# Reordered output-projection products in the feed-forward stages, with separate waits for the high and low halves of the hidden activations

A Trainium2 kernel in raw Bass, reviewed for correctness before it was run.

## The reference

~~~python
import math
import jax, jax.numpy as jnp
from jax import lax
import numpy as np
D_MODEL = 1024
BATCH = 1
SEQ = 256
DEPTH = 2
MIX_A = 512
SGU_GROUPS = 4
SGU_DG = MIX_A // SGU_GROUPS
CHUNK = 128
N_Q_HEADS = 8
N_KV_HEADS = 2
HEAD_DIM = 64
GQ = N_Q_HEADS // N_KV_HEADS
MIX_B = N_Q_HEADS * HEAD_DIM
MIX_WIDTH = MIX_A + MIX_B
WINDOW = 128
BLOCK = 128
N_BUCKETS = 32
MAX_DISTANCE = 128
D_FF = 2816
IN_COLS = 2 * MIX_A + MIX_B + 2 * N_KV_HEADS * HEAD_DIM
EPS = 1e-6
NEG_INF = -1e30
kernel_name = "hybrid_sgu_swa_macaron_encoder"
def _rmsnorm(x, g):
    x32 = x.astype(jnp.float32)
    inv = lax.rsqrt(jnp.mean(x32 * x32, axis=-1, keepdims=True) + EPS)
    return (x32 * inv).astype(x.dtype) * g
def _swiglu(h, w_in, w_out):
    gu = h @ w_in
    gate, up = jnp.split(gu, 2, axis=-1)
    return (jax.nn.silu(gate) * up) @ w_out
def _t5_bucket(rel):
    nb = N_BUCKETS // 2
    ret = (rel > 0).astype(np.int32) * nb
    n = np.abs(rel)
    max_exact = nb // 2
    large = max_exact + (np.log(np.maximum(n, 1).astype(np.float32) / max_exact)
                         / math.log(MAX_DISTANCE / max_exact) * (nb - max_exact)).astype(np.int32)
    large = np.minimum(large, nb - 1)
    return ret + np.where(n < max_exact, n, large).astype(np.int32)
def _spatial_gating(a_proj, norm_g, w_s, b_s):
    B, S, _ = a_proj.shape
    z = jax.nn.gelu(a_proj)
    u, v = jnp.split(z, 2, axis=-1)
    v = _rmsnorm(v.reshape(B, S, SGU_GROUPS, SGU_DG), norm_g.reshape(SGU_GROUPS, SGU_DG))
    vc = v.reshape(B, S // CHUNK, CHUNK, SGU_GROUPS, SGU_DG)
    s = jnp.einsum('gpq,bcqgd->bcpgd', w_s, vc) + b_s.T[:, :, None]
    return u * s.reshape(B, S, MIX_A)
def _windowed_gqa(q, k, v, q_g, k_g, sink, rel_bias):
    B, S, _ = q.shape
    nB = S // BLOCK
    q = _rmsnorm(q.reshape(B, S, N_Q_HEADS, HEAD_DIM), q_g)
    k = _rmsnorm(k.reshape(B, S, N_KV_HEADS, HEAD_DIM), k_g)
    v = v.reshape(B, S, N_KV_HEADS, HEAD_DIM)
    pad = ((0, 0), (BLOCK, BLOCK), (0, 0), (0, 0))
    kp = jnp.pad(k, pad).reshape(B, nB + 2, BLOCK, N_KV_HEADS, HEAD_DIM)
    vp = jnp.pad(v, pad).reshape(B, nB + 2, BLOCK, N_KV_HEADS, HEAD_DIM)
    kw = jnp.concatenate([kp[:, :-2], kp[:, 1:-1], kp[:, 2:]], axis=2)
    vw = jnp.concatenate([vp[:, :-2], vp[:, 1:-1], vp[:, 2:]], axis=2)
    qb = q.reshape(B, nB, BLOCK, N_KV_HEADS, GQ, HEAD_DIM)
    s = jnp.einsum('bnqhgd,bnkhd->bnhgqk', qb, kw).astype(jnp.float32) * (HEAD_DIM ** -0.5)
    rel = np.arange(3 * BLOCK)[None, :] - BLOCK - np.arange(BLOCK)[:, None]
    bias = rel_bias[_t5_bucket(rel)]
    bias = jnp.transpose(bias, (2, 0, 1)).reshape(N_KV_HEADS, GQ, BLOCK, 3 * BLOCK).astype(jnp.float32)
    key_pos = np.arange(nB)[:, None] * BLOCK + np.arange(3 * BLOCK)[None, :] - BLOCK
    valid = (np.abs(rel) <= WINDOW)[None] & ((key_pos >= 0) & (key_pos < S))[:, None, :]
    s = jnp.where(jnp.asarray(valid)[None, :, None, None], s + bias, NEG_INF)
    sink_l = sink.astype(jnp.float32).reshape(N_KV_HEADS, GQ)[None, None, :, :, None, None]
    m = jnp.maximum(jnp.max(s, axis=-1, keepdims=True), sink_l)
    p = jnp.exp(s - m)
    p = p / (jnp.sum(p, axis=-1, keepdims=True) + jnp.exp(sink_l - m))
    o = jnp.einsum('bnhgqk,bnkhd->bnqhgd', p.astype(vw.dtype), vw)
    return o.reshape(B, S, MIX_B)
def setup_inputs(seed: int = 0) -> dict:
    key = jax.random.key(seed)
    ks = jax.random.split(key, 20)
    f = jnp.float32
    nrm = lambda k, shape, scale: jax.random.normal(k, shape, f) * scale
    gain = lambda k, shape: 1.0 + 0.05 * jax.random.normal(k, shape, f)
    return {
        "x": jax.random.normal(ks[0], (BATCH, SEQ, D_MODEL), f),
        "ffn1_norm": gain(ks[1], (DEPTH, D_MODEL)),
        "ffn1_w_in": nrm(ks[2], (DEPTH, D_MODEL, 2 * D_FF), D_MODEL ** -0.5),
        "ffn1_w_out": nrm(ks[3], (DEPTH, D_FF, D_MODEL), D_FF ** -0.5),
        "mix_norm": gain(ks[4], (DEPTH, D_MODEL)),
        "w_mix_in": nrm(ks[5], (DEPTH, D_MODEL, IN_COLS), D_MODEL ** -0.5),
        "sgu_norm": gain(ks[6], (DEPTH, MIX_A)),
        "sgu_w": nrm(ks[7], (DEPTH, SGU_GROUPS, CHUNK, CHUNK), 0.5 * CHUNK ** -0.5),
        "sgu_b": gain(ks[8], (DEPTH, SGU_GROUPS, CHUNK)),
        "q_norm": gain(ks[9], (DEPTH, HEAD_DIM)),
        "k_norm": gain(ks[10], (DEPTH, HEAD_DIM)),
        "sink": nrm(ks[11], (DEPTH, N_Q_HEADS), 0.5),
        "rel_bias": nrm(ks[12], (N_BUCKETS, N_Q_HEADS), 0.5),
        "w_mix_out": nrm(ks[13], (DEPTH, MIX_WIDTH, D_MODEL), MIX_WIDTH ** -0.5),
        "ffn2_norm": gain(ks[14], (DEPTH, D_MODEL)),
        "ffn2_w_in": nrm(ks[15], (DEPTH, D_MODEL, 2 * D_FF), D_MODEL ** -0.5),
        "ffn2_w_out": nrm(ks[16], (DEPTH, D_FF, D_MODEL), D_FF ** -0.5),
    }
def reference(x, ffn1_norm, ffn1_w_in, ffn1_w_out, mix_norm, w_mix_in, sgu_norm, sgu_w, sgu_b,
              q_norm, k_norm, sink, rel_bias, w_mix_out, ffn2_norm, ffn2_w_in, ffn2_w_out):
    for l in range(DEPTH):
        x = x + 0.5 * _swiglu(_rmsnorm(x, ffn1_norm[l]), ffn1_w_in[l], ffn1_w_out[l])
        h = _rmsnorm(x, mix_norm[l])
        p = h @ w_mix_in[l]
        a_proj = p[..., :2 * MIX_A]
        q = p[..., 2 * MIX_A:2 * MIX_A + MIX_B]
        kv_w = N_KV_HEADS * HEAD_DIM
        k = p[..., 2 * MIX_A + MIX_B:2 * MIX_A + MIX_B + kv_w]
        v = p[..., 2 * MIX_A + MIX_B + kv_w:]
        out_a = _spatial_gating(a_proj, sgu_norm[l], sgu_w[l], sgu_b[l])
        out_b = _windowed_gqa(q, k, v, q_norm[l], k_norm[l], sink[l], rel_bias)
        x = x + jnp.concatenate([out_a, out_b], axis=-1) @ w_mix_out[l]
        x = x + 0.5 * _swiglu(_rmsnorm(x, ffn2_norm[l]), ffn2_w_in[l], ffn2_w_out[l])
    return x
_drawn_inputs = setup_inputs
def setup_inputs(seed=0):
    import zlib
    import numpy as np
    out = dict(_drawn_inputs(seed))
    spreads = {}
    factors = {'sgu_norm': 3.929, 'q_norm': 8.0, 'k_norm': 8.0, 'sink': 8.0}
    for name, (base, spread) in spreads.items():
        noise = np.random.default_rng([zlib.crc32(name.encode()), seed]).standard_normal(out[name].shape)
        drawn = base * np.exp(spread * noise) if base else spread * noise
        out[name] = __import__('jax').numpy.asarray(drawn.astype(out[name].dtype))
    for name, factor in factors.items():
        out[name] = (out[name] * factor).astype(out[name].dtype)
    return out
~~~

## The kernel before

This version passed the check below.

Parts that the change does not touch are left out, as marked.

~~~python
from contextlib import ExitStack
import numpy as np
import concourse.bass as bass
from concourse import mybir
F32 = mybir.dt.float32
F32R = mybir.dt.float32r
BF16 = mybir.dt.bfloat16
ACT = mybir.ActivationFunctionType
ALU = mybir.AluOpType
AX_X = mybir.AxisListType.X
P = 128
EPS = 1e-6
NEG_INF = -1e30
WINDOW = 128
N_BUCKETS = 32
MAX_DISTANCE = 128
SLOTS = 5
RAW = 5
UNIT = 2048
FC = 256
OUT_TILES = (4, 6, 0, 2)
QUADS = (3, 7)
SINGLES = (0, 1, 2, 5, 6, 9, 10)
TERMS = ("B11", "T1", "T2", "T3", "B22", "B21", "T4")
MIX = ("KV", "Q0", "Q1", "V0", "V1", "U0", "U1", "M0", "M1", "M2", "M3")
LAYERS = 2
def quad_of(c):
    return {3: 3, 4: 3, 7: 7, 8: 7}.get(c)
def stage_made(s):
# ... lines 30 to 55 left out
MADE, USED = whole(stage_made), whole(stage_used)
NTH_MADE = {u: i for i, u in enumerate(MADE)}
NTH_USED = {u: i for i, u in enumerate(USED)}
# ... lines 59 to 62 left out
LAST_READ = {"B11": "T4", "B12": "T3", "B21": "T4", "B22": "B22"}
# ... lines 64 to 76 left out
RAW_SLOT, RAW_BEFORE, RAW_COUNT = places()
RAW_OF = {"B11": "B11", "B21": "B21", "B22": "B22", "T1": "B11", "T2": "B11", "T4": "B11", "T3": "B12"}
HT_SLOT = {0: 0, 1: 1, 2: 0, 5: 1, 3: 0, 4: 1, 6: 0, 9: 1, 7: 0, 8: 1, 10: 0}
HT_BEFORE = {5: 1, 6: 3, 9: 4, 3: 5, 7: 9}
def raw_of(u):
    return RAW_SLOT[u if u[1] != "sum" else (u[0], "sum", u[2], RAW_OF[u[3]])]
def slot_of(u):
    return NTH_MADE[u] % SLOTS
def n_made(u):
# ... lines 86 to 88 left out
def counts(of_stage):
    return {(s, *e): i + 1 for i, (s, e) in enumerate((s, e) for s in range(2 * LAYERS) for e in of_stage(s))}
def by_trip(s, c):
    return c != 10 and (c > 0 or s > 0)
def both(cs):
    return [(c, t) for c in cs for t in range(2)]
SILU_ORDER = counts(lambda s: both((0, 1, 2, 5, 3, 6, 9, 7, 10)))
H_ORDER = SILU_ORDER
HT_ORDER = H_ORDER
HT_PSUM_ORDER = counts(lambda s: [(c, t) for c in (0, 10) if not by_trip(s, c) for t in range(2)])
TRIP_ORDER = counts(lambda s: [(c,) for c in (0, 1, 2, 5, 3, 6, 9, 7) if by_trip(s, c)])
TRIP_B_ORDER = counts(lambda s: [(c,) for c in QUADS])
GU_ORDER = counts(lambda s: [(c,) for c in SINGLES])
ADD_ORDER = counts(lambda s: [(c, n) for c in QUADS for n in ("T1", "T3", "T2", "T4")])
SNAP_ORDER = counts(lambda s: [(c, n) for c in QUADS for n in ("s1", "s2", "s3")])
SUM_ORDER = counts(lambda s: [(c, n) for c in QUADS for n in ("up1", "up0", "gate0")])
# ... lines 105 to 128 left out
FILLS = ["k0", "k1", "q0", "q1", "p0a", "p0b", "p1a", "p1b", "p2a", "p2b", "p3a", "p3b"]
ROW_HALVES = (slice(0, 64), slice(64, 128))
BY_ACT = [n for n in FILLS if not n.endswith("b")]
BY_DVE = [n for n in FILLS if n.endswith("b") or n[0] in "kq"]
PROJ = ["KV", "Q", "V", "U"]
TAKEN = ["KV0", "KV1", "Q0", "Q1", "V0", "V1", "U0", "U1"]
NORMED = ["K0", "K1", "Q0", "Q1", "V0", "V1"]
def encoder(nc, x, ffn1_norm, ffn1_w_in, ffn1_w_out, mix_norm, w_mix_in, sgu_norm, sgu_w, sgu_b,
            q_norm, k_norm, sink, rel_bias, w_mix_out, ffn2_norm, ffn2_w_in, ffn2_w_out, out):
    _, S, D = x.shape
    DEPTH = ffn1_w_in.shape[0]
    DFF = ffn1_w_out.shape[1]
    NCH = DFF // FC
    MIX_A = sgu_norm.shape[1]
    NG = sgu_w.shape[1]
    HD = q_norm.shape[1]
    NH = sink.shape[1]
    KT = D // P
# ... lines 147 to 153 left out
    RELS = 2 * S - 1
    COPIES = 16
    x_rows = nc.dram_tensor("x_rows", (2, P, D // 2), F32, kind="Internal").ap()
    h_rows = nc.dram_tensor("h_rows", (2, P, 2 * FC), F32, kind="Internal").ap()
    g_rows = nc.dram_tensor("g_rows", (P, 2 * FC), F32, kind="Internal").ap()
    a_rows = nc.dram_tensor("a_rows", (DEPTH, 2, P, MIX_A), F32, kind="Internal").ap()
    bias_rows = nc.dram_tensor("bias_rows", (NH, COPIES, RELS), F32, kind="Internal").ap()
    with ExitStack() as ctx:
        def sb(name, shape, dt=F32):
            return ctx.enter_context(nc.sbuf_tensor(name, shape, dt))
        def bank(name):
            return ctx.enter_context(nc.psum_tensor(name, [P, 512], F32))
        def sem(name):
            return ctx.enter_context(nc.semaphore(name))
# ... lines 168 to 207 left out
        NROW = 60
# ... lines 209 to 211 left out
        G_Q, G_K, G_B = 3 * KT, 3 * KT + 1, 3 * KT + 2
# ... lines 213 to 225 left out
        U = [bank("U0"), bank("U1")]
        TR = [bank("TR0"), bank("TR1")]
        BANKS = {0: U, 1: TR, 2: U, 5: U, 6: [U[1], TR[1]], 9: [U[1], TR[1]], 10: [TR[1], U[0]]}
        QUAD_BANKS = {3: (TR[0], U[0], TR[1]), 7: (TR[0], U[1], U[0])}
        acc = [[bank("C0"), bank("C1")], [bank("D0"), bank("D1")]]
        C0, C1 = acc[0]
        PROJ_BANK = {"KV0": U[0], "KV1": U[1], "Q0": C0, "Q1": C1, "V0": U[0], "V1": U[1],
                     "U0": acc[1][0], "U1": U[0]}
        PV, SG = acc[1][1], U[1]
        HT = {0: [C1, acc[1][1]], 10: [TR[0], U[1]]}
# ... lines 236 to 339 left out
        def _(sp):
# ... lines 341 to 361 left out
            def load_first(L, u, parts=(0, 1)):
# ... lines 363 to 366 left out
                for part in parts:
                    done, ks = (first_loaded[u], unit_loaded[RAW_SLOT[unit]])[part], slice(2 * part, 2 * part + 2)
                    for g in range(2):
                        sp.dma_start(d[:, ks, g, :], w_in[0][L, :, 4 * u + 2 * part:4 * u + 2 * part + 2,
# ... lines 371 to 405 left out
            def load_h(s, c):
                n = TRIP_ORDER[s, c]
                sp.wait_ge(h_stored, 16 * n)
                if n > 1:
                    sp.wait_ge(hT_lo_done, n_h_rest(n - 1))
                for g in range(4):
                    src = bass.AP(h_rows.tensor, TRIP_ORDER[s, c] % 2 * P * 2 * FC + g * P, [[2 * FC, 32], [32 * 2 * FC, 4], [1, P]])
# ... lines 413 to 531 left out
            for t, half in ((0, 0), (0, 1), (1, 0)):
                sp.wait_ge(x_new, n_x_new(DEPTH - 1, 2, t, half))
                cols = slice(half * 512, (half + 1) * 512)
                sp.dma_start(out_tiles[t][:, cols], xs[:, t, cols]).then_inc(stored, 16)
            sp.wait_ge(x_new, n_x_new(DEPTH - 1, 2, 1, 1))
# ... lines 537 to 609 left out
        def _(act):
            def hi_of(u, cols=slice(0, UNIT)):
                if slot_before(u) is not None:
                    act.wait_ge(units_used, slot_before(u))
                return act.activation(w_hi[:, slot_of(u), cols], raw[:, raw_of(u), cols], ACT.Copy)
            def split(u):
                r, n = landed(u)
# ... lines 617 to 625 left out
            def split_first(L, p):
                u = (2 * L, "in", 0, p)
                act.wait_ge(first_loaded[p], 32 * (L + 1))
                hi_of(u, slice(0, UNIT // 2)).then_inc(half_hi, 1)
            def split_rest(L, p):
                u = (2 * L, "in", 0, p)
                r, n = landed(u)
                act.wait_ge(unit_loaded[r], n)
                act.activation(w_hi[:, slot_of(u), UNIT // 2:], raw[:, raw_of(u), UNIT // 2:], ACT.Copy).then_inc(hi_ready, 1)
            def silu(s, c, t):
                if t == 0:
# ... lines 637 to 641 left out
                if c == 1:
                    act.wait_ge(h_done, H_ORDER[s, 0, t])
                if c in (6, 10) and t == 0:
                    act.wait_ge(h_done, H_ORDER[s, c - 3, 1])
                act.activation(gate[:, t, :], BANKS[c][t][:, 0:FC], ACT.Silu, scale=inv[:, t:t + 1]).then_inc(silu_done, 1)
# ... lines 647 to 662 left out
            def take_hT(s, c, t):
# ... lines 664 to 666 left out
                act.activation(hT_hi[:, 0, :, t * P:(t + 1) * P],
                               HT[c][t][:, 0:FC].rearrange("p (k n) -> p k n", k=2), ACT.Copy).then_inc(hT_hi_done, 1)
            def round_h(s, c):
                act.wait_ge(h_loaded, 64 * TRIP_ORDER[s, c])
                if c in HT_BEFORE:
                    act.wait_ge(units_used, n_used((s, "out", HT_BEFORE[c])))
                for kk in range(2):
                    act.activation(h_as_tokens(hT_hi[:, HT_SLOT[c], kk, :]), h_as_loaded(h_cols, kk), ACT.Copy
                                   ).then_inc(hT_hi_done, 1)
            def round_pair(s, c, t):
                if t == 0:
# ... lines 678 to 681 left out
                act.activation(pair_as_tokens(hT_hi, t), pair_as_loaded(h_cols if t == 1 else g_cols), ACT.Copy
                               ).then_inc(hT_hi_done, 1)
            def sum_squares(L, ph, t):
                if ph < 0:
                    act.wait_ge(x_loaded[t], 16)
                else:
                    act.wait_ge(x_new, n_x_new(L, ph, t, 1))
                if ph >= 0 or t == 1:
                    act.wait_ge(ms_done, n_inv(L, ph + 1, t) - 1)
                act.activation(sq[:, :].bitcast(BF16), xs[:, t, :], ACT.Square, accum_out=ms[:, t:t + 1]).then_inc(ms_done, 1)
            def take_xT_back(L, q):
                for half in range(2):
                    act.wait_ge(xg_done, n_tran(L, q, 1, half))
                    ks = slice(4 * half, 4 * half + 4)
                    act.activation(by_tokens(xT_hi[:, ks, P:2 * P]), by_channel(xgs[1][:, half, :]), ACT.Copy
                                   ).then_inc(xT_hi_done, 1)
# ... lines 698 to 702 left out
            def ffn(L, f, after):
# ... lines 704 to 708 left out
                def term(c, name):
                    split_term(s, c, name)
                last = after is None and L == DEPTH - 1
                if s == 0:
                    sum_squares(0, -1, 1)
# ... lines 714 to 939 left out
        def _(dve):
            steps = 0
            def step(ins):
# ... lines 943 to 945 left out
                dve.wait_ge(dve_step, steps)
            def lo_of(u, cols=slice(0, UNIT)):
                return dve.tensor_tensor(w_lo[:, slot_of(u), cols], raw[:, raw_of(u), cols],
                                         w_hi[:, slot_of(u), cols].bitcast(F32), ALU.subtract)
            def split(u):
                dve.wait_ge(hi_ready, n_made(u))
                lo_of(u).then_inc(lo_ready, 1)
            def split_first(L, p):
                dve.wait_ge(half_hi, L * 2 + (p + 1))
                lo_of((2 * L, "in", 0, p), slice(0, UNIT // 2)).then_inc(half_lo, 1)
            def split_rest(L, p):
                u = (2 * L, "in", 0, p)
                dve.wait_ge(hi_ready, n_made(u))
                lo_of(u, slice(UNIT // 2, UNIT)).then_inc(lo_ready, 1)
            def add_term(s, c, name):
                to, other = {"T1": ("B11", "B12"), "T2": ("B11", "B22"), "T3": ("B12", "B22"), "T4": ("B11", "B21")}[name]
# ... lines 962 to 968 left out
            def multiply(s, c, t):
                dve.wait_ge(silu_done, SILU_ORDER[s, c, t])
                if c in (6, 10) and t == 0:
                    dve.wait_ge(h_turned, TRIP_ORDER[s, c - 3])
                up, silu_ = BANKS[c][t][:, FC:2 * FC], gate[:, t, :]
                if not by_trip(s, c):
                    dve.scalar_tensor_tensor(out=h[:, t, :], in0=up, scalar=0.5, in1=silu_, op0=ALU.mult, op1=ALU.mult
                                             ).then_inc(h_done, 1)
# ... lines 977 to 993 left out
            def multiply_pair(s, c, t):
# ... lines 995 to 1001 left out
                for k in range(4):
                    cols = slice(k * P, (k + 1) * P)
                    last = dve.scalar_tensor_tensor(out=h_blocks.rearrange("p (g k n) -> p k g n", g=4, k=4)[:, k, :, :],
                                                    in0=up[:, cols].rearrange("p (g n) -> p g n", g=4), scalar=-0.5,
# ... lines 1006 to 1018 left out
            def rest_h(s, c):
                for kk in range(2):
                    dve.wait_ge(hT_hi_done, HT_ORDER[s, c, kk])
                    dve.tensor_tensor(h_as_tokens(hT_lo[:, HT_SLOT[c], kk, :]), h_as_loaded(h_cols, kk),
                                      h_as_tokens(hT_hi[:, HT_SLOT[c], kk, :]).bitcast(F32), ALU.subtract).then_inc(hT_lo_done, 1)
            def rest_pair(s, c, t):
                dve.wait_ge(hT_hi_done, HT_ORDER[s, c, t])
                dve.tensor_tensor(pair_as_tokens(hT_lo, t), pair_as_loaded(h_cols if t == 1 else g_cols),
                                  pair_as_tokens(hT_hi, t).bitcast(F32), ALU.subtract).then_inc(hT_lo_done, 1)
            def combine_x(s):
                def block(t, half):
                    v = xgs[t][:, half, :]
                    return by_channel(v) if t == 1 and s > 0 else v.rearrange("p (k i n) -> p k i n", k=4, i=4)
                def as_block(v):
                    return v.rearrange("p (k i n) -> p k i n", k=4, i=4)
# ... lines 1034 to 1045 left out
            def take_hT(s, c, t):
                dve.wait_ge(hT_hi_done, HT_ORDER[s, c, t])
                cols = slice(t * P, (t + 1) * P)
                dve.tensor_tensor(hT_lo[:, 0, :, cols], HT[c][t][:, 0:FC].rearrange("p (k n) -> p k n", k=2),
                                  hT_hi[:, 0, :, cols].bitcast(F32), ALU.subtract).then_inc(hT_lo_done, 1)
            def residual(L, ph, t):
                if t == 0:
# ... lines 1053 to 1055 left out
                else:
                    if ph == 2 and L == DEPTH - 1:
                        dve.wait_ge(units_used, n_used((2 * L + 1, "out", 8)))
                        xq = xs[:, 1, 768:1024]
                        dve.scalar_tensor_tensor(out=xq, in0=acc[1][1][:, 256:512], scalar=inv[:, 1:2], in1=xq,
                                                 op0=ALU.mult, op1=ALU.add).then_inc(part_added, 1)
                        dve.wait_ge(part_added, 1)
                    dve.wait_ge(half_sum, L * 2 + (ph // 2 + 1))
                for half in range(2):
                    if t == 1 and half == 1 and ph == 2 and L == DEPTH - 1:
                        for q in range(2):
                            if q == 0:
# ... lines 1068 to 1070 left out
                            xq = xs[:, 1, 512 + 256 * q:768 + 256 * q]
                            dve.scalar_tensor_tensor(out=xq, in0=(acc[1][1], U[0])[q][:, 0:256],
                                                     scalar=inv[:, 1:2], in1=xq,
                                                     op0=ALU.mult, op1=ALU.add).then_inc(x_new, 1)
                        return
                    if t == 1 and half == 1 and ph != 1:
                        dve.wait_ge(units_used, n_used((2 * L + ph // 2, "out", 10)))
                        dve.sem_inc(turns_dve, 1)
                    xh = xs[:, t, half * 512:(half + 1) * 512]
                    dve.scalar_tensor_tensor(out=xh, in0=acc[t][half][:, :], scalar=1.0 if ph == 1 else inv[:, t:t + 1], in1=xh,
                                             op0=ALU.mult, op1=ALU.add).then_inc(x_new, 1)
                    if t == 1 and (ph == 1 or (ph == 2 and L < DEPTH - 1)):
                        dve.wait_ge(x_new, n_x_new(L, ph, 1, half))
                        dve.transpose(x_turns[:, half, :].rearrange("p (g k n) -> p g k n", g=4, k=4),
                                      xh.rearrange("p (k g n) -> p g k n", g=4, k=4)).then_inc(x_turned, 1)
            def take_xT_back(L, q):
# ... lines 1087 to 1092 left out
                for half in range(2):
                    dve.wait_ge(xT_hi_done, n_tran(L, q, 1, half))
                    ks = slice(4 * half, 4 * half + 4)
                    dve.tensor_tensor(by_tokens(xT_lo[:, ks, P:2 * P]), by_channel(xgs[1][:, half, :]),
                                      by_tokens(xT_hi[:, ks, P:2 * P]).bitcast(F32), ALU.subtract).then_inc(xT_lo_done, 1)
# ... lines 1098 to 1103 left out
            def take_xT_lo(L, q, t, half):
                dve.wait_ge(xT_hi_done, n_tran(L, q, t, half))
                ks, cols = slice(4 * half, 4 * half + 4), slice(t * P, (t + 1) * P)
                dve.tensor_tensor(xT_lo[:, ks, cols], xgs[t][:, half, :].rearrange("p (k n) -> p k n", k=4),
                                  xT_hi[:, ks, cols].bitcast(F32), ALU.subtract).then_inc(xT_lo_done, 1)
# ... lines 1109 to 1288 left out
            def scale_v(L, t):
                dve.wait_ge(rstd_done, n_of(L, NORMED, f"V{t}"))
                for g in range(NG):
                    cols = slice(g * P, (g + 1) * P)
                    last = dve.scalar_tensor_tensor(out=gv[:, t, cols], in0=gv[:, t, cols],
                                                    scalar=rstd[:, 20 + 4 * t + g:21 + 4 * t + g],
                                                    in1=sgain[:, cols], op0=ALU.mult, op1=ALU.mult)
                last.then_inc(v_normed, 1)
            def biased(L, r):
# ... lines 1298 to 1300 left out
                for i in range(4):
                    hh = 4 * half + i
                    c = t * NH + hh
                    ins = dve.tensor_tensor_reduce(
                        sc[:, r % 2, i, :], acc[0][i % 2][:, (i // 2) * S:(i // 2 + 1) * S],
                        bias[:, hh, (1 - t) * P:(1 - t) * P + S], 1.0, sinks[:, hh:hh + 1],
                        ALU.add, ALU.max, mx[:, c:c + 1])
# ... lines 1308 to 1322 left out
            def normalise(L, r):
                t, half = divmod(r, 2)
                c = t * NH + 4 * half
                cs = slice(c, c + 4)
                dve.wait_ge(probs_ready, L * 4 + (r + 1))
                step(dve.tensor_tensor(dtot[:, cs], den[:, cs], esink[:, cs], ALU.add))
# ... lines 1329 to 1333 left out
            def take_o_lo(L, t):
                dve.wait_ge(o_hi_done, L * 2 + (t + 1))
                cols = slice(t * P, (t + 1) * P)
                dve.tensor_tensor(xT_lo[:, 4:8, cols], PV[:, :].rearrange("p (k n) -> p k n", k=4),
                                  xT_hi[:, 4:8, cols].bitcast(F32), ALU.subtract).then_inc(o_lo_done, 1)
            def gated(L, t):
                dve.wait_ge(sg_ready, L * 2 + (t + 1))
                dve.wait_ge(proj_taken, n_of(L, TAKEN, f"U{t}"))
                for g in range(NG):
                    cols = slice(g * P, (g + 1) * P)
                    last = dve.scalar_tensor_tensor(out=gv[:, t, :].rearrange("p (j g n) -> p g j n", j=4, g=NG)[:, g, :, :],
                                                    in0=SG[:, cols].rearrange("p (j n) -> p j n", j=4),
# ... lines 1346 to 1351 left out
            def take_a_lo(L, t):
                dve.wait_ge(a_hi_done, L * 2 + (t + 1))
                cols = slice(t * P, (t + 1) * P)
                dve.tensor_tensor(by_tokens(xT_lo[:, 0:4, cols]), by_channel(gv[:, t, :]),
                                  by_tokens(xT_hi[:, 0:4, cols]).bitcast(F32), ALU.subtract).then_inc(a_lo_done, 1)
# ... lines 1357 to 1410 left out
                take_o_lo(L, 0)
                scale_v(L, 1)
                gated(L, 0)
                evacuate(L, "p3b", p_halves[1])
                split((2 * L, "mix", "M0"))
                split((2 * L, "mix", "M1"))
                gated(L, 1)
                take_o_lo(L, 1)
                split((2 * L, "mix", "M2"))
                split((2 * L, "mix", "M3"))
                take_a_lo(L, 0)
                split((2 * L + 1, "in", 0, 0))
                take_a_lo(L, 1)
                residual(L, 1, 0)
                split((2 * L + 1, "in", 0, 1))
                take_xT(L, 2, 0)
                residual(L, 1, 1)
                ffn(L, 1, None)
        @block.tensor
        def _(pe):
            def split_ready(u):
                pe.wait_ge(lo_ready, n_made(u))
            def products(outs, x_hi, x_lo, slot, cols, start, stop, reopened=False):
                for out_, c in zip(outs, cols):
                    pe.matmul(out_, x_hi, w_hi[:, slot, c], start=start, stop=False, skip_group_check=reopened)
                    pe.matmul(out_, x_hi, w_lo[:, slot, c], start=False, stop=False, skip_group_check=reopened)
                for out_, c in zip(outs, cols):
                    last = pe.matmul(out_, x_lo, w_hi[:, slot, c], start=False, stop=stop, skip_group_check=reopened)
                return last
            def project(unit, t, u, dst, width):
                halves = unit[0] % 2 == 0 and unit[1:3] == ("in", 0)
                if halves:
                    pe.wait_ge(half_lo, unit[0] + u + 1)
                else:
                    split_ready(unit)
                n = UNIT // width
                for kk in range(n):
                    if halves and kk == n // 2:
                        split_ready(unit)
                    k = n * u + kk
                    last = products([dst], xT_hi[:, k, t * P:(t + 1) * P], xT_lo[:, k, t * P:(t + 1) * P], slot_of(unit),
                                    [slice(kk * width, (kk + 1) * width)], k == 0, k == KT - 1)
                if t == 1:
                    last.then_inc(units_used, 1)
                return last
            def sum_out(unit, t, lhs_hi, lhs_lo, start, stop, used):
                split_ready(unit)
                for kk in range(2):
                    last = products([acc[t][0][:, :], acc[t][1][:, :]], lhs_hi(kk), lhs_lo(kk), slot_of(unit),
                                    [slice(kk * D + n * 512, kk * D + (n + 1) * 512) for n in range(2)],
                                    start and kk == 0, stop and kk == 1)
                if used:
                    last.then_inc(units_used, 1)
                return last
            def term_product(s, c, name, bank_):
                u = (s, "sum", c, name)
                j = {"T1": 0, "T3": 1, "T2": 2, "B22": 3}.get(name)
                split_ready(u)
                for k in range(4):
                    if j is None:
                        kx, t = {"B11": (k, 0), "B21": (4 + k, 0), "T4": (4 + k, 1)}[name]
                        x_hi, x_lo = xT_hi[:, kx, t * P:(t + 1) * P], xT_lo[:, kx, t * P:(t + 1) * P]
                    else:
                        x_hi, x_lo = [xc[:, i, j, k * P:(k + 1) * P] for i in range(2)]
                    opened = name not in ("B11", "B21", "T1")
                    last = products([bank_], x_hi, x_lo, slot_of(u), [slice(k * 512, (k + 1) * 512)],
                                    k == 0 and not opened, k == 3, opened)
                last.then_inc(units_used, 1)
            def transpose_x(L, q, t):
                for half in range(2):
                    for i in range(4):
                        k = 4 * half + i
                        last = pe.transpose(TR[half][:, i * P:(i + 1) * P], xs[:, t, k * P:(k + 1) * P], ident[:, :])
                    last.then_inc(xT_psum, 1)
            def enter_first():
                def product(t, k, w_of):
                    kk = k % 4
                    return pe.matmul(U[t][:, :], xT_hi[:, k, t * P:(t + 1) * P], w_of[:, k // 4, kk * 512:(kk + 1) * 512],
                                     start=k == 0 and w_of is w_hi, stop=False)
                def high_high(t, ks):
                    for k in ks:
                        product(t, k, w_hi)
                def high_low(t, ks):
                    for k in ks:
                        last = product(t, k, w_lo)
                    return last
                def low_high(t, ks, stop=False):
                    for k in ks:
                        last = pe.matmul(U[t][:, :], xT_lo[:, k, t * P:(t + 1) * P],
                                         w_hi[:, k // 4, (k % 4) * 512:(k % 4 + 1) * 512],
                                         start=False, stop=stop and k == KT - 1)
                    return last
                pe.wait_ge(half_hi, 1)
                pe.wait_ge(xT_hi_done, n_tran(0, 0, 0, 0))
                high_high(0, (0, 1))
                pe.wait_ge(xT_lo_done, n_tran(0, 0, 0, 0))
# ... lines 1507 to 1520 left out
                pe.wait_ge(xT_lo_done, n_tran(0, 0, 0, 1))
                low_high(0, (4, 5))
                pe.wait_ge(half_lo, 2)
                high_low(0, (4, 5))
                for u in range(2):
                    ks = range(4 * u, 4 * u + 4)
                    pe.wait_ge(xT_hi_done, n_tran(0, 0, 1, u))
                    high_high(1, ks)
                    high_low(1, ks)
                    pe.wait_ge(xT_lo_done, n_tran(0, 0, 1, u))
                    low_high(1, ks, True).then_inc(units_used, 1)
                    if u == 0:
                        pe.wait_ge(hi_ready, n_made((0, "in", 0, 1)))
                        high_high(0, (6, 7))
                        split_ready((0, "in", 0, 1))
                        high_low(0, (6, 7))
                        low_high(0, (6, 7), True).then_inc(gu_ready, 1)
            def last_columns():
                slot = slot_of((2 * DEPTH - 1, "out", 10))
                for q, to in enumerate((acc[1][1][:, 0:256], U[0][:, 0:256])):
                    if q == 0:
                        pe.wait_ge(part_added, 1)
                    for kk in range(2):
                        c = slice(kk * D + 512 + 256 * q, kk * D + 768 + 256 * q)
                        h_hi, h_lo = hT_hi[:, 0, kk, P:2 * P], hT_lo[:, 0, kk, P:2 * P]
                        pe.matmul(to, h_hi, w_hi[:, slot, c], start=q == 1 and kk == 0, stop=False, skip_group_check=q == 0)
                        pe.matmul(to, h_hi, w_lo[:, slot, c], start=False, stop=False, skip_group_check=q == 0)
                        last = pe.matmul(to, h_lo, w_hi[:, slot, c], start=False, stop=kk == 1, skip_group_check=q == 0)
                    last.then_inc(quarter_sum if q == 0 else units_used, 1)
            def ffn(L, f):
                s = 2 * L + f
                def enter(c, t, u):
                    last = project((s, "in", c, u), t, u, BANKS[c][t][:, :], 2 * FC)
                    if t == 0 and u == 1:
                        last.then_inc(gu_ready, 1)
                def enter_entry(t, u):
                    pe.wait_ge(xT_lo_done, n_tran(L, 2 * f, t, u))
                    enter(0, t, u)
                def transpose_h(c, t):
                    pe.wait_ge(h_done, H_ORDER[s, c, t])
                    for kk in range(2):
                        last = pe.transpose(HT[c][t][:, kk * P:(kk + 1) * P], h[:, t, kk * P:(kk + 1) * P], ident[:, :])
                    last.then_inc(hT_psum, 1)
                def leave(c, t, last_of_all=False):
                    if quad_of(c):
                        pe.wait_ge(hT_lo_done, HT_ORDER[s, quad_of(c), t])
                    else:
                        pe.wait_ge(hT_lo_done, HT_ORDER[s, c, 1 if by_trip(s, c) else t])
                    cols, i = slice(t * P, (t + 1) * P), HT_SLOT[c]
                    last = sum_out((s, "out", c), t, lambda kk: hT_hi[:, i, kk, cols], lambda kk: hT_lo[:, i, kk, cols],
                                   c == 0, last_of_all or c == 10, t == 1)
                    if t == 0 and c == 10:
                        last.then_inc(acc_ready, 1)
                def leave_both(c):
                    leave(c, 0)
                    leave(c, 1)
                def enter_halves(c, u):
                    for t in range(2):
                        pe.wait_ge(h_done, H_ORDER[s, {5: 2, 9: 6}[c], t])
                        enter(c, t, u)
                def quad(c):
                    a, b, d = [x_[:, :] for x_ in QUAD_BANKS[c]]
                    term_product(s, c, "B11", a)
                    leave_both({3: 1, 7: 3}[c])
                    if c == 3:
                        pe.wait_ge(h_done, H_ORDER[s, 1, 1])
                    else:
                        pe.wait_ge(sums_added, SUM_ORDER[s, 3, "gate0"])
                    pe.wait_ge(xc_lo_done, 4 * s + 1)
                    term_product(s, c, "T1", d)
                    if c == 3:
                        enter_halves(c + 2, 0)
                    else:
                        leave_both(4)
                    pe.wait_ge(sums_copied, SNAP_ORDER[s, c, "s1"])
                    pe.wait_ge(xc_lo_done, 4 * s + 3)
                    term_product(s, c, "T2", a)
                    if c == 3:
                        leave_both(2)
                    else:
                        enter_halves(c + 2, 0)
                    pe.wait_ge(sums_copied, SNAP_ORDER[s, c, "s2"])
                    term_product(s, c, "T3", a)
                    if c == 7:
                        leave_both(6)
                    enter(c + 2, 0, 1)
                    enter(c + 2, 1, 1)
                    pe.wait_ge(sums_added, SUM_ORDER[s, c, "up1"])
                    pe.wait_ge(xc_lo_done, 4 * s + 4)
                    term_product(s, c, "B22", d)
                    pe.wait_ge(h_done, H_ORDER[s, c + 2, 0])
                    term_product(s, c, "B21", b)
                    pe.wait_ge(sums_copied, SNAP_ORDER[s, c, "s3"])
                    term_product(s, c, "T4", a)
                    pe.wait_ge(h_done, H_ORDER[s, c + 2, 1])
                    enter(c + 3, 0, 0)
# ... lines 1617 to 1664 left out
                leave(10, 0)
                leave(8, 1, f == 1 and L == DEPTH - 1)
                pe.wait_ge(x_new, n_x_new(L, 2 * f, 0, 1))
                pe.wait_ge(hT_lo_done, HT_ORDER[s, 10, 1])
                if f == 1:
                    if L < DEPTH - 1:
# ... lines 1671 to 1675 left out
                for n in range(2):
                    if n == 1 and f == 1 and L == DEPTH - 1:
                        last_columns()
                        break
                    for kk in range(2):
                        last = products([acc[1][n][:, :]], hT_hi[:, 0, kk, P:2 * P], hT_lo[:, 0, kk, P:2 * P],
                                        slot_of(final), [slice(kk * D + n * 512, kk * D + (n + 1) * 512)],
                                        False, kk == 1, f == 1 and L == DEPTH - 1)
                    last.then_inc(half_sum if n == 0 else units_used, 1)
            def fill(L, name, blocks):
# ... lines 1686 to 1697 left out
            def scores(L, r):
# ... lines 1699 to 1701 left out
                for i in range(4):
                    pair, rows_ = 2 * half + i // 2, slice((i % 2) * HD, (i % 2 + 1) * HD)
                    dst = acc[0][i % 2][:, (i // 2) * S:(i // 2 + 1) * S]
                    k_hi = kT_hi[rows_, half, :].rearrange("p (t n) -> p t n", t=2)
                    pe.matmul(dst, qT_hi[rows_, t, pair, :], k_hi, start=True, stop=False)
                    pe.matmul(dst, qT_hi[rows_, t, pair, :], kT_lo[rows_, :, half, :], start=False, stop=False)
                    last = pe.matmul(dst, qT_lo[rows_, t, pair, :], k_hi, start=False, stop=True)
                last.then_inc(scores_ready, 1)
            def probs_T(L, r):
# ... lines 1711 to 1718 left out
                for i in range(4):
                    for b in range(2):
                        c = (2 * i + b) * HD
                        for part, rows_ in enumerate(ROW_HALVES):
                            last = pe.transpose(to[part][:, c:c + HD], sc[rows_, r % 2, i, b * P:(b + 1) * P],
                                                ident[rows_, rows_])
                            if i == 3 and b == 1:
                                last.then_inc(tr_filled, 1)
            def weighted(L, r):
# ... lines 1728 to 1739 left out
            def spatial(L, t):
# ... lines 1741 to 1743 left out
                for g in range(NG):
                    cols = slice(g * P, (g + 1) * P)
                    last = pe.matmul(SG[:, cols], wsT[:, cols], gv[:, t, cols], start=True, stop=True)
                last.then_inc(sg_ready, 1)
            def tiles(v, t):
                return [v[:, t, i * P:(i + 1) * P] for i in range(4)]
            def mix_out_of(L, i, t):
                cols = slice(t * P, (t + 1) * P)
                return sum_out((2 * L, "mix", f"M{i}"), t, lambda kk: xT_hi[:, OUT_TILES[i] + kk, cols],
                               lambda kk: xT_lo[:, OUT_TILES[i] + kk, cols], i == 0, i == 3, t == 1)
            def warm_up(n, tile):
# ... lines 1755 to 1770 left out
            for L in range(DEPTH):
# ... lines 1772 to 1802 left out
                scores(L, 2)
                project((2 * L, "mix", "U0"), 0, 0, acc[1][0][:, :], MIX_A)
                weighted(L, 0)
                probs_T(L, 1)
                scores(L, 3)
                project((2 * L, "mix", "U1"), 0, 1, acc[1][0][:, :], MIX_A).then_inc(proj_ready, 1)
                weighted(L, 1)
                probs_T(L, 2)
# ... lines 1811 to 1835 left out
_INS = ["x", "ffn1_norm", "ffn1_w_in", "ffn1_w_out", "mix_norm", "w_mix_in", "sgu_norm", "sgu_w", "sgu_b",
        "q_norm", "k_norm", "sink", "rel_bias", "w_mix_out", "ffn2_norm", "ffn2_w_in", "ffn2_w_out"]
def kernel(**inputs):
# ... lines 1839 to 1841 left out
    from concourse.bass_utils import run_bass_kernel_spmd as _run
    nc = _bacc.Bacc("TRN2", target_bir_lowering=False, num_devices=1)
    arrays, args = {}, []
    for name in _INS:
        a = _np.ascontiguousarray(inputs[name])
        arrays[f"in_{name}_dram"] = a
        args.append(nc.dram_tensor(f"in_{name}_dram", a.shape, _mybir.dt.from_np(a.dtype), kind="ExternalInput").ap())
    args.append(nc.dram_tensor("out_0_dram", arrays["in_x_dram"].shape, _mybir.dt.float32, kind="ExternalOutput").ap())
# ... lines 1850 to 1853 left out
~~~

## The change

The output projection of each feed-forward chunk needs `hT_hi` for two of its three product families and `hT_lo` only for the third. `leave` now waits only for `hT_hi_done`, and `sum_out` issues all the high-activation products for both column halves and both `kk`. It then waits for `hT_lo_done` and adds the `hT_lo` by `w_hi` products. TensorE can thus start eight 512-column matmuls while VectorE is still subtracting the low half. The mixer's output projection uses the same function with `n_lo=0` and gains no new wait.

~~~diff
--- before.py
+++ after.py
@@ -1452,14 +1452,22 @@
                                     [slice(kk * width, (kk + 1) * width)], k == 0, k == KT - 1)
                 if t == 1:
                     last.then_inc(units_used, 1)
                 return last
-            def sum_out(unit, t, lhs_hi, lhs_lo, start, stop, used):
+            def sum_out(unit, t, lhs_hi, lhs_lo, start, stop, used, n_lo=0):
                 split_ready(unit)
+                slot = slot_of(unit)
                 for kk in range(2):
-                    last = products([acc[t][0][:, :], acc[t][1][:, :]], lhs_hi(kk), lhs_lo(kk), slot_of(unit),
-                                    [slice(kk * D + n * 512, kk * D + (n + 1) * 512) for n in range(2)],
-                                    start and kk == 0, stop and kk == 1)
+                    for n in range(2):
+                        cols = slice(kk * D + n * 512, kk * D + (n + 1) * 512)
+                        pe.matmul(acc[t][n][:, :], lhs_hi(kk), w_hi[:, slot, cols], start=start and kk == 0, stop=False)
+                        pe.matmul(acc[t][n][:, :], lhs_hi(kk), w_lo[:, slot, cols], start=False, stop=False)
+                if n_lo:
+                    pe.wait_ge(hT_lo_done, n_lo)
+                for kk in range(2):
+                    for n in range(2):
+                        last = pe.matmul(acc[t][n][:, :], lhs_lo(kk), w_hi[:, slot, kk * D + n * 512:kk * D + (n + 1) * 512],
+                                         start=False, stop=stop and kk == 1)
                 if used:
                     last.then_inc(units_used, 1)
                 return last
             def term_product(s, c, name, bank_):
@@ -1562,14 +1570,15 @@
                         last = pe.transpose(HT[c][t][:, kk * P:(kk + 1) * P], h[:, t, kk * P:(kk + 1) * P], ident[:, :])
                     last.then_inc(hT_psum, 1)
                 def leave(c, t, last_of_all=False):
                     if quad_of(c):
-                        pe.wait_ge(hT_lo_done, HT_ORDER[s, quad_of(c), t])
+                        n_h = HT_ORDER[s, quad_of(c), t]
                     else:
-                        pe.wait_ge(hT_lo_done, HT_ORDER[s, c, 1 if by_trip(s, c) else t])
+                        n_h = HT_ORDER[s, c, 1 if by_trip(s, c) else t]
+                    pe.wait_ge(hT_hi_done, n_h)
                     cols, i = slice(t * P, (t + 1) * P), HT_SLOT[c]
                     last = sum_out((s, "out", c), t, lambda kk: hT_hi[:, i, kk, cols], lambda kk: hT_lo[:, i, kk, cols],
-                                   c == 0, last_of_all or c == 10, t == 1)
+                                   c == 0, last_of_all or c == 10, t == 1, n_h)
                     if t == 0 and c == 10:
                         last.then_inc(acc_ready, 1)
                 def leave_both(c):
                     leave(c, 0)
~~~

## The check

The check is the build for the chip, then a run in the instruction-level simulator with its race detector on. The run must end, and the outputs must be finite and agree with the reference within bounds. The ways it can end:

A. it passes
B. a data race: two accesses to the same memory (SBUF, PSUM or DRAM) that nothing orders, a PSUM bank conflict among them
C. a semaphore race: a wait that different increments can meet, or an increment or clear that is not ordered with a wait and can change what the wait sees
D. deadlock or hang: instructions wait on each other for ever, whether the build finds the cycle, the simulator stops, or the run times out
E. NaN or inf turns up in an output or on the way
F. wrong values: finite, but they differ from the reference by more than the check allows
G. a read of memory that was never written or still holds another tile's data, or an access out of bounds
H. the build refuses the kernel: no space, an operand or instruction that the hardware rules do not allow, or a check of the builder such as low-precision accumulation
I. the chip stops the program with an error

## The review, before the run

**What moved.** Before, every matmul of `leave` ran after `hT_lo_done`. Now eight matmuls per call run after `hT_hi_done` alone. When `leave` returns, PE has still passed the same low wait, so later instructions lose no ordering. Only three things are newly exposed: the early reads of `hT_hi`, the early reads of `w_hi`/`w_lo`, and the early writes of `acc[t][n]`.

**Semaphore counts.** `hT_hi_done` is raised only by ACT, in `take_hT`, `round_h` and `round_pair`.
- Stage 0 counts are chunk 0: 1, 2; chunk 1: 3, 4; chunk 2: 5, 6; chunk 5: 7, 8; chunk 3: 9, 10; and so on up to 18. Each stage has 18.
- VectorE already waits on `hT_hi_done` with the same `HT_ORDER` values, so the numbering fits both semaphores.
- By-trip chunks use index 1, so both `kk` tiles are present. Pairs use `quad_of(c)`.
- No new cycle appears, since the low half already implied the high half.

**Weights.** `split_ready(unit)` still comes before any `w_hi` or `w_lo` read. `units_used` sits on the last low matmul at `t == 1`, so slots are not released early.

**Accumulation.** Per bank, the first matmul is `kk == 0` with `start`. `stop` falls on the low product at `kk == 1`. The two banks were interleaved before as well. The sum has the same twelve products in another order, so numerics are safe.

**`hT_hi`/`hT_lo` reuse.** ACT's `HT_BEFORE` waits use `units_used`, which still follows the low reads. PE order between chunks is unchanged.

**The `acc` banks.** For chunks other than 0, PE only adds to its own open sums. `leave(10, 0)` writes `acc[0]`, while `HT[10]` is `TR[0]`, `U[1]`, so those are disjoint. For chunk 0 of stages 1 to 3, the earlier `residual` reads are ordered through `x_new`, the `xT` path and `enter_entry`'s `xT_lo_done` wait.

Chunk 0 of stage 0 differs. `by_trip(0, 0)` is false, so its hidden values are transposed on PE into `HT = {0: [C1, acc[1][1]], ...}`, and `C1` is `acc[0][1]`. Each staging bank is therefore one of the destinations of `leave(0, t)`.

VectorE's `take_hT` waits for `hT_hi_done`, reads `HT[c][t][:, 0:FC]` from that bank, and then raises `hT_lo_done`. The old low wait kept PE off the bank until this read finished. Now `hT_hi_done >= 1` releases both engines:
- PE runs two matmuls into C0, then a `start=True` matmul into all 512 columns of C1.
- VectorE reads columns 0:256 of C1.

At count 2 the same happens on `acc[1][1]`. ACT's own read is covered, because the increment sits on it. `n_lo` comes after the offending writes. The Trainium skill's PSUM page says TensorE writing and VectorE reading the same bank and quadrant together is a collision, so this is not harmless overlap.

**What could still order it.** `split_ready((0, "out", 0))` waits on VectorE's `lo_ready`. If VectorE splits that unit after both `take_hT(0, 0, t)` calls, its program order closes the gap. Another VectorE increment that PE awaits before `leave(0, t)` could do the same.

VectorE's feed-forward order is left out, so this must be inferred:
- The visible mixer tail splits M2 and M3 before `take_a_lo`.
- Five weight slots let an output unit be split well before its activations.
- The change saves time only where the low half arrives after the weight split.

These point to the split coming first, with nothing left to order the read. Stage 0 is bound by weight arrival, though, so the opposite order is possible.

**Least trust:** `leave(0, t)` in stage 0, the `acc[t][1]` write against VectorE's read of `HT[0][t]`.

Chances: A 0.35, B 0.58, C 0.01, D 0.01, E 0.01, F 0.02, G 0.01, H 0.01, I 0.00.

Forecast: B

## The result

The version failed with a data race.

~~~text
PsumBankConflict: PSUM bank conflict (core 0): PE WRITE(C1) and the earlier DVE READ(C1) both use PSUM bank 5, partitions 0-31, and nothing orders them: the earlier instruction is DVE instruction #22 and engine PE is only synchronized with DVE instructions through #21. Two engines may not access one 2048-byte PSUM bank within the same 32-partition quadrant at the same time, reads included and whether or not their bytes overlap (here partitions 0-127 on DVE and 0-127 on PE): the bank is one single-ported RAM per partition and the hardware does not arbitrate. On trn2 the NEFF runs to completion and NRT reports TRAINIUM_NC_ERROR_TYPE_PSUM_COLLISION (NRT_EXEC_COMPLETED_WITH_ERR, code 1004), a colliding read can return corrupted data and a colliding Activation or DVE write is mostly dropped; measured for every pairing of a PE write, an Activation read or write and a DVE read or write in one block, clean across quadrants and across banks. Order the two with a semaphore wait, or put them on different banks. (neuron-cc's scheduler fences such pairs, in a pass concourse does not run; Tile serializes the accesses to each PSUM bank.)
Prior Instruction I-2402 : DVE TensorTensor wait:S[hT_hi_done]>=1 out=[dt.float32r@hT_lo_set:[[1024, 128], [256, 2], [1, 128]]] in=[dt.float32@C1_set:[[512, 128], [1, 256]], dt.float32@hT_hi_set:[[1024, 128], [256, 2], [1, 128]]] op=AluOpType.subtract  update:S[hT_lo_done]++1
Current Instruction I-4105 :  PE Matmult out=[dt.float32@C1_set:[[512, 128], [1, 512]]] in=[dt.float32r@w_hi_set+8704:[[10240, 128], [1, 512]], dt.float32r@hT_hi_set:[[1024, 128], [1, 128]]] start_tensor_calc=True stop_tensor_calc=False tile_size=(128, 128) tile_position=(0, 0) 
~~~

## The repair

A later version passed the same check. Against the failing version:

~~~diff
--- before.py
+++ after.py
@@ -1568,19 +1568,19 @@
                     pe.wait_ge(h_done, H_ORDER[s, c, t])
                     for kk in range(2):
                         last = pe.transpose(HT[c][t][:, kk * P:(kk + 1) * P], h[:, t, kk * P:(kk + 1) * P], ident[:, :])
                     last.then_inc(hT_psum, 1)
                 def leave(c, t, last_of_all=False):
                     if quad_of(c):
                         n_h = HT_ORDER[s, quad_of(c), t]
                     else:
                         n_h = HT_ORDER[s, c, 1 if by_trip(s, c) else t]
-                    pe.wait_ge(hT_hi_done, n_h)
+                    pe.wait_ge(hT_lo_done if c == 0 and not by_trip(s, c) else hT_hi_done, n_h)
                     cols, i = slice(t * P, (t + 1) * P), HT_SLOT[c]
                     last = sum_out((s, "out", c), t, lambda kk: hT_hi[:, i, kk, cols], lambda kk: hT_lo[:, i, kk, cols],
                                    c == 0, last_of_all or c == 10, t == 1, n_h)
                     if t == 0 and c == 10:
                         last.then_inc(acc_ready, 1)
                 def leave_both(c):
                     leave(c, 0)
                     leave(c, 1)
                 def enter_halves(c, u):
~~~

## Why

`hT_lo_done` did two jobs in stage 0, chunk 0. It said that `hT_lo` was ready as an operand. It also said that VectorE had finished reading the PSUM bank that staged the transposed hidden values. The change treated it as the first job only.

`by_trip(0, 0)` is false, so PE transposes that chunk into `HT = {0: [C1, acc[1][1]], ...}`. `C1` is `acc[0][1]`. The staging bank for `t == 0` is therefore the second destination of `leave(0, 0)`.

The order of events is as follows.

1. ACT's `take_hT` reads C1 into `hT_hi` and raises `hT_hi_done` to 1. `HT_ORDER[0, 0, 0]` is 1.
2. VectorE's `take_hT` waits for that same count, subtracts from `HT[c][t][:, 0:FC]`, and raises `hT_lo_done`. This is DVE instruction #22: its first input is 256 columns of C1.
3. PE in `leave(0, 0)` also waits for `hT_hi_done` to reach 1 and, in `sum_out`, for the split weights. It issues two matmuls into C0, then a `start` matmul into all 512 columns of C1.

The operands in the message fit step 3. `w_hi_set+8704` in rows of 10240 is 4 × 2048 + 512: slot 4, columns 512 to 1023, which is `kk = 0`, `n = 1`. `hT_hi_set` at offset 0 is slot 0, `kk = 0`, `t = 0`. `start_tensor_calc=True` matches `start and kk == 0`.

`pe.wait_ge(hT_lo_done, n_lo)` still exists, but it comes after this write. `split_ready(unit)` does not help either. PE had already passed it, yet "engine PE is only synchronized with DVE instructions through #21". So the VectorE split of this unit precedes the read in VectorE's order.

The curing line is `pe.wait_ge(hT_lo_done if c == 0 and not by_trip(s, c) else hT_hi_done, n_h)`. For chunk 0 of stage 0, PE again waits for the increment carried by the VectorE read itself, before any of `leave`'s writes to the bank. That is a real ordering. It also covers `hT_hi`, because VectorE waits for `hT_hi_done` before that increment. At `t == 1` it orders the writes of `acc[1][1]` after the read of `HT[0][1]` in the same way. The later low wait is then redundant for this chunk and harmless.

Every other `leave` call keeps the early wait. The by-trip chunks take their hidden values from `h_cols` or `g_cols`, and chunk 10 stages in `TR[0]` and `U[1]`, outside `acc`. The reordering of products in `sum_out`, and the mixer's `n_lo=0` path, are unchanged by the repair, so the order of the products is not by itself the fault.

The evidence does not show which VectorE instruction #21 is. It does not show the `t == 1` collision either, since the run stopped at the first conflict. It gives no measure of the time gained.

## On a chip

It would do harm on a chip if the two accesses met in time: the tool message and the Trainium skill's page "PSUM — Partial Sum Buffer" both say that a PE write against a VectorE read in one bank and quadrant raises a collision error (status 1004) and can corrupt the read. From the code, the `start` matmul also overwrites columns 0 to 255 that VectorE may have yet to read, so `hT_lo` could be wrong even without an exact collision.

## The review in hindsight

The review was right in letter, place and mechanism. The deciding step was asking where the hidden values of chunk 0 sit before they reach SBUF. It expanded `HT` and found that "Each staging bank is therefore one of the destinations of `leave(0, t)`". It then saw that `hT_hi_done` releases PE and VectorE at the same count. The `start` matmul into C1 that it named, after two matmuls into C0, is the PE instruction in the tool message.

It left one question open: whether `split_ready((0, "out", 0))` closes the gap through VectorE's program order. VectorE's order for that stage is left out above, so it could not be settled by reading, and the message settles it with "#21". One of the three arguments offered there was indirect: "The change saves time only where the low half arrives after the weight split" infers an order from the benefit the change hopes for, not from any line, although the order it points to was the real one.

## What to carry to other kernels

When a wait is weakened or moved later, list everything the old wait ordered, not only the operand it is named after. A semaphore on an instruction that reads PSUM also tells PE that this read is over, but it need not speak for another engine's read of the same bank: here ACT and VectorE both read C1, and `hT_hi_done` covered ACT's read but not VectorE's. Expand the bank aliases for each special case, here chunk 0 of stage 0, where `by_trip` is false and the staging banks belong to `acc`, and check whether the matmuls moved ahead of the wait write the bank that the awaited instruction still reads.
